# A change to a kernel

A Trainium2 kernel in Tile. Each change is traced through the code before it is run; then its result is given, and at the end why.

## The inputs

From the reference program:

~~~python
D_MODEL = 1024
BATCH = 1
SEQ = 512
DEPTH = 1
CHUNK = 64
D_MIX = D_MODEL
D_RNN = D_MIX // 2
RNN_BLOCKS = 8
RNN_BLOCK = D_RNN // RNN_BLOCKS
CONV_WIDTH = 4
RG_C = 8.0
N_HEADS = 8
HEAD_DIM = 64
D_ATTN = N_HEADS * HEAD_DIM
IDX_HEADS = 8
IDX_DIM = 64
TOPK_KEYS_MAX = 256
Q_BLOCK = 128
N_EXPERTS = 32
TOPK_EXPERTS = 4
D_FF = D_MODEL
SWIGLU_ALPHA = 1.702
SWIGLU_LIMIT = 7.0
MOE_BLOCK = 256
EPS = 1e-6
IN_SPLITS = [D_RNN, D_RNN, D_ATTN, D_ATTN, D_ATTN, IDX_HEADS * IDX_DIM, IDX_DIM, IDX_HEADS]
D_IN = sum(IN_SPLITS)
kernel_name = "hybrid_rglru_dsa_moe_adaln"
_drawn_inputs = setup_inputs
def setup_inputs(seed: int = 0) -> dict:
    key = jax.random.key(seed)
    ks = jax.random.split(key, 26)
    f32 = jnp.float32
    L = DEPTH
    def nrm(k, shape, scale):
        return jax.random.normal(k, shape, f32) * scale
    a_c = jax.random.uniform(ks[12], (L, D_RNN), f32, 0.81, 0.998)
    sig = a_c ** (1.0 / RG_C)
    return {
        "x": nrm(ks[0], (BATCH, SEQ, D_MODEL), 1.0),
        "c": nrm(ks[1], (BATCH, D_MODEL), 1.0),
        "w_ada": nrm(ks[2], (L, D_MODEL, 6 * D_MODEL), 0.5 * D_MODEL ** -0.5),
        "b_ada": nrm(ks[3], (L, 6 * D_MODEL), 0.02),
        "norm1_g": 1.0 + nrm(ks[4], (L, D_MODEL), 0.02),
        "w_in": nrm(ks[5], (L, D_MODEL, D_IN), D_MODEL ** -0.5),
        "conv_w": nrm(ks[6], (L, CONV_WIDTH, D_RNN), CONV_WIDTH ** -0.5),
        "conv_b": nrm(ks[7], (L, D_RNN), 0.02),
        "w_rg_a": nrm(ks[8], (L, RNN_BLOCKS, RNN_BLOCK, RNN_BLOCK), RNN_BLOCK ** -0.5),
        "b_rg_a": nrm(ks[9], (L, D_RNN), 0.02),
        "w_rg_x": nrm(ks[10], (L, RNN_BLOCKS, RNN_BLOCK, RNN_BLOCK), RNN_BLOCK ** -0.5),
        "b_rg_x": nrm(ks[11], (L, D_RNN), 0.02),
        "lru_lambda": jnp.log(sig) - jnp.log1p(-sig),
        "q_norm_g": 1.0 + nrm(ks[13], (L, HEAD_DIM), 0.02),
        "k_norm_g": 1.0 + nrm(ks[14], (L, HEAD_DIM), 0.02),
        "kidx_norm_g": 1.0 + nrm(ks[15], (L, IDX_DIM), 0.02),
        "rg_out_g": 1.0 + nrm(ks[16], (L, D_RNN), 0.02),
        "attn_out_g": 1.0 + nrm(ks[17], (L, D_ATTN), 0.02),
        "w_out": nrm(ks[18], (L, D_MIX, D_MODEL), D_MIX ** -0.5),
        "norm2_g": 1.0 + nrm(ks[19], (L, D_MODEL), 0.02),
        "w_router": nrm(ks[20], (L, D_MODEL, N_EXPERTS), D_MODEL ** -0.5),
        "b_router": nrm(ks[21], (L, N_EXPERTS), 0.01),
        "w1": nrm(ks[22], (L, N_EXPERTS, D_MODEL, 2 * D_FF), D_MODEL ** -0.5),
        "b1": nrm(ks[23], (L, N_EXPERTS, 2 * D_FF), 0.02),
        "w2": nrm(ks[24], (L, N_EXPERTS, D_FF, D_MODEL), D_FF ** -0.5),
        "b2": nrm(ks[25], (L, N_EXPERTS, D_MODEL), 0.02),
    }
def setup_inputs(seed=0):
    import zlib
    import numpy as np
    out = dict(_drawn_inputs(seed))
    spreads = {}
    factors = {'norm1_g': 3.487,
     'conv_b': 3.69,
     'b_rg_a': 8.0,
     'b_rg_x': 8.0,
     'q_norm_g': 8.0,
     'k_norm_g': 8.0,
     'kidx_norm_g': 4.812,
     'rg_out_g': 8.0,
     'attn_out_g': 8.0,
     'norm2_g': 3.954,
     'b_router': 7.618,
     'b1': 8.0,
     'b2': 43.744}
    for name, (base, spread) in spreads.items():
        noise = np.random.default_rng([zlib.crc32(name.encode()), seed]).standard_normal(out[name].shape)
        drawn = base * np.exp(spread * noise) if base else spread * noise
        out[name] = __import__('jax').numpy.asarray(drawn.astype(out[name].dtype))
    for name, factor in factors.items():
        out[name] = (out[name] * factor).astype(out[name].dtype)
    return out
~~~

## The kernel

This version passes the check below. Parts that the changes do not touch are left out, as marked.

~~~python
from contextlib import ExitStack
from functools import partial
import concourse.bass as bass
import concourse.tile as tile
from concourse import mybir
from concourse._compat import with_exitstack
F32 = mybir.dt.float32
F32R = mybir.dt.float32r
BF = mybir.dt.bfloat16
I32 = mybir.dt.int32
AF = mybir.ActivationFunctionType
OP = mybir.AluOpType
AX = mybir.AxisListType
PSUM = bass.MemoryType.PSUM
DRAM = bass.MemoryType.DRAM
S, D, H, HD, E, FF = 512, 1024, 8, 64, 32, 1024
NT = S // 128
KD = D // 128
EPS = 1e-6
NEG = -1.0e30
GONE = -3.0e38
LIMIT = 7.0
GLU_MAX = 6.9999532
CAP = 128
ARENA = 191
SLOT = 16
MAGIC = float(0x5F1FFFF9)
def at(ap, off, dims):
    return bass.AP(tensor=ap.tensor, offset=ap.offset + off, ap=dims)
@with_exitstack
def layer(ctx, tc, x, c, w_ada, b_ada, norm1_g, w_in, conv_w, conv_b, w_rg_a, b_rg_a, w_rg_x, b_rg_x,
# ... lines 32 to 34 left out
    V, A, T, G = nc.vector, nc.scalar, nc.tensor, nc.gpsimd
    dbg = dbg or {}
    def dump(name, t):
        if name in dbg:
            nc.gpsimd.dma_start(dbg[name], t)
    const = ctx.enter_context(tc.tile_pool(name="const", bufs=1))
    dram = ctx.enter_context(tc.tile_pool(name="dram", bufs=1, space=DRAM))
    psp = ctx.enter_context(tc.tile_pool(name="psp", bufs=1, space=PSUM))
    base = (nc.sbuf_usable_end - ARENA * 1024) // 1024 * 1024
    views = {}
    h2_d = dram.tile([S, D], F32, name="h2_d")
    mod_d = dram.tile([4, D], F32, name="mod_d")
    out_rows = out[0]
    bk = [psp.tile([128, 512], F32, name=f"bank{i}") for i in range(8)]
    turn = {}
    def bank(*which):
        n = turn[which] = turn.get(which, -1) + 1
        return bk[which[n % len(which)]]
    def mem(kb, *shape, dt=F32):
        n = 1
        for d in shape:
            n *= d
        key = (kb, n, dt)
        if key not in views:
            assert kb * 1024 % 32 == 0 and kb * 1024 + n * (2 if dt == BF else 4) <= nc.sbuf_usable_end - base
            views[key] = nc.alloc_sbuf_tensor_at(f"mem{len(views)}", [128, n], dt, offset=base + int(kb * 1024)).ap()
        v = views[key]
        if len(shape) > 1:
            names = "abcd"[:len(shape)]
            v = v.rearrange(f"p ({' '.join(names)}) -> p {' '.join(names)}", **dict(zip(names, shape)))
        return v
    def pair(kb, blocks, n, per, src):
        step = per * n / 256
        raw = [mem(kb + step * j, per, n) for j in range(blocks // per)]
        for j, t in enumerate(raw):
            src(t, slice(j * per, j * per + per))
        return raw, [mem(kb + step * j, per, n, dt=F32R) for j in range(blocks // per)]
    R = [SLOT * i for i in range(7)]
# ... lines 73 to 93 left out
    part = mem(R[6], NT, D)
# ... lines 95 to 98 left out
    G.iota(jp, pattern=[[1, 128]], base=0, channel_multiplier=-1)
    ident = const.tile([128, 128], F32)
    V.tensor_scalar(ident, jp, 0.0, None, op0=OP.is_equal)
    later = const.tile([128, 128], BF)
    V.tensor_scalar(later, jp, 0.0, None, op0=OP.is_gt)
    onesb = const.tile([128, 128], BF)
    V.memset(onesb, 1.0)
    ones = const.tile([128, 32], F32)
    V.memset(ones, 1.0)
    slots = const.tile([128, 128], BF)
    G.iota(slots, pattern=[[1, 128]], base=0, channel_multiplier=0, allow_small_or_imprecise_dtypes=True)
    tok = const.tile([128, NT], F32)
    G.iota(tok, pattern=[[128, NT]], base=0, channel_multiplier=1, allow_small_or_imprecise_dtypes=True)
    fold = const.tile([128, E], F32)
# ... lines 113 to 115 left out
    g2r = const.tile([128, D], F32)
    def rstd_of(ss, n, name, t=None):
        if t is None:
            t = const.tile([128, 3, ss.shape[-1]], F32, name=name, tag=name, bufs=2)
# ... lines 120 to 122 left out
        V.tensor_scalar(yi, v.bitcast(I32), 1, None, op0=OP.logical_shift_right)
# ... lines 124 to 128 left out
        return y
    def hilo(hi, lo, src, sub=None):
        A.copy(hi, src)
        (sub or V).tensor_sub(lo, src, hi)
    def mm3(p, ah, al, bh, bl, k, n):
        T.matmul(p, ah, bh, start=(k == 0), stop=False)
        T.matmul(p, al, bh, start=False, stop=False)
        T.matmul(p, ah, bl, start=False, stop=(k == n - 1))
    for i in range(NT):
        nc.sync.dma_start(xn[:, i], x[0, i * 128:(i + 1) * 128, :])
    cc = const.tile([128, KD], F32)
    nc.scalar.dma_start(cc, at(c, 0, [[KD, 128], [1, KD]]))
    bcols = const.tile([128, 3, KD], F32)
# ... lines 142 to 147 left out
    def load_ada(v, k, n):
        t = ada[2 * (1 - v) + k // 4]
        nc.sync.dma_start(t[:, k % 4:k % 4 + n], wa_v[:, k:k + n, v * D:(v + 1) * D])
# ... lines 151 to 155 left out
    for src, n in ((conv_w, 16), (conv_b, 4), (b_rg_a, 4), (b_rg_x, 4), (lru_lambda, 4), (rg_out_g, 4), (attn_out_g, 4)):
        nc.gpsimd.dma_start(sv[r0:r0 + n, :], at(src, 0, [[128, n], [1, 128]]))
        r0 += n
    for src in (q_norm_g, k_norm_g, kidx_norm_g):
        nc.gpsimd.dma_start(sv[r0:r0 + 1, :], at(src, 0, [[0, 1], [0, 2], [1, 64]]))
        r0 += 1
    def load_vki(t, ks):
        nc.sync.dma_start(t[:, :, 0:256], wi_v[:, ks, 2304:2560])
        nc.sync.dma_start(t[:, :, 256:328], wi_v[:, ks, 3072:3144])
    def load_in(kb, c0, n=512):
        return pair(kb, KD, n, 2, lambda t, ks: nc.sync.dma_start(t, wi_v[:, ks, c0:c0 + n]))
    def part_of(t, a, b):
        return [v[:, :, a:b] for v in t[0]], [v[:, :, a:b] for v in t[1]]
    ss = const.tile([128, NT], F32)
# ... lines 170 to 179 left out
    xT = [mem(112 + 2 * k, S) for k in range(4)] + [mem(131.375 + 2 * k, S) for k in range(4)]
# ... lines 181 to 185 left out
    cs = const.tile([128, KD], F32)
    A.activation(cs, cc, AF.Tanh, scale=0.5)
    V.scalar_tensor_tensor(cs, cs, 1.0, cc, op0=OP.add, op1=OP.mult)
# ... lines 189 to 200 left out
    A1 = const.tile([128, KD], F32)
    B1 = const.tile([128, KD], F32)
# ... lines 203 to 211 left out
    svt = const.tile([128, 43], F32)
# ... lines 213 to 223 left out
    coef = const.tile([128, 4], F32)
    A.activation(coef, svt[:, 28:32], AF.Exp, scale=-1.0)
    A.activation(coef, coef, AF.Ln, bias=1.0)
    V.tensor_scalar(coef, coef, -4.0, None, op0=OP.mult)
    npiece = [0]
    def split_in(raw, low, sub=None):
        npiece[0] += 1
        hi = mem(whi_at[(npiece[0] + 1) % 2], KD, raw[0].shape[2], dt=F32R)
        for q in range(4):
            hilo(hi[:, 2 * q:2 * q + 2], low[q], raw[q], sub)
        return hi, lambda k: low[k // 2][:, k % 2]
    def tok_piece(t, evac, sub=None):
        n = t[0][0].shape[2]
        hi, lo = split_in(*t, sub)
        for i in range(NT):
            p = bank(0, 1)
            sl = slice(i * 128, (i + 1) * 128)
            for k in range(KD):
                mm3(p[:, :n], hh[:, k, sl], hl[:, k, sl], hi[:, k, :], lo(k), k, KD)
            evac(i, p)
    def ch_piece(t, evac, b0, sub=None):
        hi, lo = split_in(*t, sub)
        for b in range(2):
            p = bank(0, 1)
            sl = slice(b * 128, (b + 1) * 128)
            for k in range(KD):
                mm3(p, hi[:, k, sl], lo(k)[:, sl], hh[:, k, :], hl[:, k, :], k, KD)
            evac(b0 + b, p)
    def halves(piece, t, evac, sub=None):
        for a in range(2):
            piece(part_of(t, 256 * a, 256 * a + 256), *evac(a), sub)
    def ev_vki(i, p):
        A.copy(zv[:, i, 256:512], p[:, 0:256])
        A.copy(kiwi[:, i, :], p[:, 256:328])
    def ev_tok(z, c0):
        return lambda i, p: A.copy(z[:, i, c0:c0 + 256], p[:, :256])
    def ev_qi(b, p):
        a, o = 2 * b, 2 * b + 1
        A.copy(qiT[0:64, a, :], p[0:64])
        V.tensor_sub(qiT[64:128, a, :], p[0:64], qiT[0:64, a, :])
        A.copy(qiT[64:128, o, :], p[64:128])
        V.tensor_sub(qiT[0:64, o, :], p[64:128], qiT[64:128, o, :])
    def ev_xr(b, p):
        A.copy(xrp[:, b, 3:], p)
    def ev_xg(b, p):
        A.copy(gx[:, b, :], p)
    hi, lo = split_in(*w_vki)
    ps = [bk[j] for j in (0, 1, 4, 5)]
    for third in range(2):
# ... lines 273 to 283 left out
    ssk = const.tile([128, NT], F32)
# ... lines 285 to 292 left out
    A.activation(kih, p, AF.Copy, scale=gki)
    V.scalar_tensor_tensor(kil, p, gki, kih, op0=OP.mult, op1=OP.subtract)
    wis = const.tile([128, NT, H], F32)
# ... lines 296 to 313 left out
    m8s = [[const.tile([128, 8], F32, name=f"m8{i}{j}") for j in range(2)] for i in range(1, NT)]
    def select(i, r):
        sc, m8 = mask[i], m8s[i - 1][r % 2]
        V.max(m8, sc)
        V.match_replace(sc, m8, sc, GONE)
        if r == 15:
            V.tensor_scalar(sc, sc, 0.5 * GONE, NEG, op0=OP.is_gt, op1=OP.mult)
# ... lines 321 to 323 left out
    def load_bd():
        G.memset(bd, 0.0)
        for g, w in enumerate((w_rg_a, w_rg_x)):
            for s in range(2):
                nc.sync.dma_start(bd[s * 64:(s + 1) * 64, g, :, s * 64:(s + 1) * 64],
                                    w[0, s::2].rearrange("b i j -> i b j"))
# ... lines 330 to 338 left out
        A.activation(m, pr, AF.Tanh, scale=0.5, bias=bra(b))
        A.activation(pi, pi, AF.Tanh, scale=0.5, bias=brx(b))
        V.scalar_tensor_tensor(u, pi, 1.0, u, op0=OP.add, op1=OP.mult)
        A.activation(a, m, AF.Exp, scale=coef[:, b:b + 1], bias=coef[:, b:b + 1])
        A.activation(m, m, AF.Tanh, scale=coef[:, b:b + 1], bias=coef[:, b:b + 1])
        A.activation(pr, a, AF.Square)
        V.scalar_tensor_tensor(m, pr, 1.0, m, op0=OP.add, op1=OP.mult)
    def rg_out():
        A.activation(rg_m, rg_m, AF.Sqrt, scale=-0.25)
        A.activation(gx, gx, AF.Gelu_apprx_tanh)
        for b in range(4):
            G.tensor_mul(rg_u[:, b], rg_u[:, b], rg_m[:, b])
            V.tensor_tensor_scan(yR[:, b], xrp[:, b, 3:], rg_u[:, b], 0.0, OP.mult, OP.add)
            G.tensor_mul(yR[:, b], gx[:, b], yR[:, b])
# ... lines 353 to 379 left out
    w_xg = load_in(R[2], 512)
    halves(ch_piece, w_xr, lambda a: (ev_xr, 2 * a), G)
    w_k = load_in(R[0], 1536)
    modulate(1)
    for b in range(4):
        rg_in(b)
    halves(ch_piece, w_xg, lambda a: (ev_xg, 2 * a), G)
    rg_out()
    brt = const.tile([128, E], F32)
    nc.scalar.dma_start(brt, at(b_router, 0, [[0, 128], [1, E]]))
    nc.scalar.dma_start(wrt, w_router[0].rearrange("(p k) e -> p k e", k=KD))
    b1h = const.tile([128, FF], F32R)
    b1f = mem(174.75, FF)
    for q in range(2):
        for s in range(2):
            nc.scalar.dma_start(b1f[64 * q + 32 * s:64 * q + 32 * s + 32], b1[0, :, q * FF:(q + 1) * FF])
    b1o = b1f.rearrange("p (f two) -> p f two", two=2)[:, :, 1]
    V.tensor_scalar(b1o, b1o, 1.0, None, op0=OP.add)
    A.copy(b1h, b1f)
    for q in range(2):
        s = slice(64 * q + 32, 64 * q + 64)
        V.tensor_sub(b1h[s], b1f[s], b1h[s])
# ... lines 402 to 405 left out
    def norm_heads(z, name, kb, tmp):
        sa = const.tile([128, NT * H], F32, name="sa" + name)
        for i in range(NT):
            sq = tmp[i % 2].rearrange("p (h d) -> p h d", h=H)
            A.activation(sq, z[:, i].rearrange("p (h d) -> p h d", h=H), AF.Square)
            V.reduce_sum(sa[:, i * H:(i + 1) * H], sq, axis=AX.X)
        return rstd_of(sa, HD, name, mem(kb, 3, NT * H)).rearrange("p (i h) -> p i h", i=NT)
    def prep_k(pr, r):
# ... lines 414 to 425 left out
    def prep_q(pr):
        p = bank(4, 5)
        for i in range(NT):
            T.transpose(p[:, i * 128:(i + 1) * 128], zq[:, i, pr * 128:(pr + 1) * 128], ident)
        for s in range(2):
            a, b = slice(64 * s, 64 * s + 64), slice(64 - 64 * s, 128 - 64 * s)
            h = 2 * pr + s
            A.activation(qT[a, h, :], p[a], AF.Copy, scale=gq[a])
            V.scalar_tensor_tensor(qT[b, h, :], p[a], gq[a], qT[a, h, :], op0=OP.mult, op1=OP.subtract)
    def rows_of(t, v):
        nc.sync.dma_start(t, at(mod_d, v * D, [[0, 128], [1, D]]))
    def split_out(a, kb, g):
        raw, low = wo[a]
        hi = mem(kb, 4, D, dt=F32R)
        for b in range(4):
            G.tensor_mul(raw[b][:, 0], raw[b][:, 0], g1r)
            A.activation(hi[:, b], raw[b][:, 0], AF.Copy, scale=g(b))
            V.scalar_tensor_tensor(low[b][:, 0], raw[b][:, 0], g(b), hi[:, b], op0=OP.mult, op1=OP.subtract)
        return hi, [v[:, 0] for v in low]
    ssA = const.tile([128, NT], F32)
# ... lines 446 to 462 left out
    def rg_out_tile(i, r, wh, wl):
        for n in range(2):
            p = bank(0, 1)
            ns = slice(n * 512, (n + 1) * 512)
            for b in range(4):
                sl = slice(i * 128, (i + 1) * 128)
                mm3(p, mh[:, b, sl], ml[:, b, sl], wh[:, b, ns], wl[b][:, ns], b, 4)
            V.scalar_tensor_tensor(part[:, i, ns], p, r[:, i:i + 1], part[:, i, ns], op0=OP.mult, op1=OP.add)
# ... lines 471 to 478 left out
    def load_wo(a):
        wo[a] = pair(R[2 * a], 4, D, 1, lambda t, bs: nc.sync.dma_start(t, wo_v[:, 4 * a + bs.start:4 * a + bs.stop]))
# ... lines 481 to 494 left out
    def attend(i):
# ... lines 496 to 498 left out
        sums = const.tile([128, 2, H], F32, name="sums", tag="sums", bufs=2)
        for h in range(H):
# ... lines 501 to 506 left out
            P, PT = Ps[natt[0] % 4], PTs[natt[0] % 4]
            low = const.tile([128, 1], F32, name="low", tag="low", bufs=4)
# ... lines 509 to 520 left out
    selb = const.tile([128, NT, E], BF)
    gts = const.tile([128, NT, E], F32)
    c0 = const.tile([128, E], F32)
    def router_weights():
        cols = const.tile([128, 2, KD], F32, name="cols2")
        for j in range(2):
            nc.sync.dma_start(cols[:, j, :], at(mod_d, (1 + j) * D, [[KD, 128], [1, KD]]))
        p = bank(7)
        for k in range(KD):
            T.matmul(p[:, :E], cols[:, 1, k:k + 1].to_broadcast([128, 128]), wrt[:, k, :], start=(k == 0), stop=(k == KD - 1))
        V.tensor_add(c0, p[:, :E], brt)
        V.tensor_mul(wrt, wrt, cols[:, 0, :, None].to_broadcast([128, KD, E]))
    def mix_tile(i, wh, wl):
        y = yB[:, i]
        ssB = const.tile([128, 1], F32, name="ssB", tag="ssB", bufs=2)
        A.activation(sqB, y, AF.Square, accum_out=ssB)
# ... lines 537 to 539 left out
        for b in range(4):
            T.transpose(p[:, b], y[:, b * 128:(b + 1) * 128], ident)
        hilo(bh, bl, p)
        o = part[:, i]
        for n in range(2):
            p = bank(0, 1)
            ns = slice(n * 512, (n + 1) * 512)
            for b in range(4):
                mm3(p, bh[:, b], bl[:, b], wh[:, b, ns], wl[b][:, ns], b, 4)
            V.scalar_tensor_tensor(o[:, ns], p, r, o[:, ns], op0=OP.mult, op1=OP.add)
        nc.sync.dma_start(out_rows[i * 128:(i + 1) * 128, :], o)
    def router_tile(i):
        o = part[:, i]
        x2T = mem(112 + 4 * (i % 2), KD, 128)
        h2 = mem(172 + 4 * (i % 2), D)
        for q in range(2):
            p = bank(4, 5)
            for k in range(4):
                T.transpose(p[:, k * 128:(k + 1) * 128], o[:, 4 * q + k::KD], ident)
            A.copy(x2T[:, 4 * q:4 * q + 4, :], p.rearrange("p (k t) -> p k t", k=4))
        ss2 = const.tile([128, 1], F32, name="ss2", tag="ss2", bufs=2)
        A.activation(h2, o, AF.Square, accum_out=ss2)
        p = bank(7)
        for k in range(KD):
            T.matmul(p[:, :E], x2T[:, k, :], wrt[:, k, :], start=(k == 0), stop=(k == KD - 1))
        r = rstd_of(ss2, D, "r2")
        lg = const.tile([128, E], F32, name="lgr", tag="lgr", bufs=2)
        V.scalar_tensor_tensor(lg, p[:, :E], r, c0, op0=OP.mult, op1=OP.add)
        if "logits" in dbg:
            nc.gpsimd.dma_start(dbg["logits"][i * 128:(i + 1) * 128, :], lg)
        m8 = const.tile([128, 12], F32, name="m8r", tag="m8r", bufs=2)
        V.max(m8[:, 0:8], lg)
        V.tensor_scalar(m8[:, 8:12], m8[:, 0:4], -1.0, None, op0=OP.mult)
        V.memset(m8[:, 4:8], 3.0e38)
        mr = const.tile([128, E], F32, name="mr", tag="mr", bufs=2)
        V.match_replace(mr, m8[:, 0:8], lg, GONE)
        V.tensor_scalar(selb[:, i, :], mr, 0.5 * GONE, None, op0=OP.is_lt)
        st = const.tile([128, 6], F32, name="str", tag="str", bufs=2)
        A.activation(st[:, 2:6], m8[:, 0:4], AF.Exp, bias=m8[:, 8:9], accum_out=st[:, 0:1])
        A.activation(lg, lg, AF.Exp, bias=m8[:, 8:9])
        for q in range(2):
            ns = slice(q * 512, (q + 1) * 512)
            V.scalar_tensor_tensor(h2[:, ns], o[:, ns], r, A2r[:, ns], op0=OP.mult, op1=OP.mult)
            (V if q else G).tensor_add(h2[:, ns], h2[:, ns], sh2r[:, ns])
        nc.sync.dma_start(h2_d[i * 128:(i + 1) * 128, :], h2)
        V.reciprocal(st[:, 1:2], st[:, 0:1])
        V.scalar_tensor_tensor(gts[:, i, :], lg, st[:, 1:2], selb[:, i, :], op0=OP.mult, op1=OP.mult)
# ... lines 587 to 605 left out
    pos = const.tile([128, NT, E], F32)
    pay = const.tile([128, NT, E, 5], BF)
# ... lines 608 to 631 left out
    cnt = const.tile([128, E], F32)
    pc = bank(2, 3)
    for j in range(NT):
        T.matmul(pc[:, :E], onesb, selb[:, j, :], start=(j == 0), stop=(j == NT - 1))
    V.tensor_copy(cnt, pc[:, :E])
    dump("gts", gts)
    dump("pos", pos)
    idx_all = const.tile([128, E], I32)
    gate_all = const.tile([128, E], F32)
    xgs = [mem(144, D), mem(112, D), mem(R[4], D)]
    ah, al = mem(116, KD, CAP, dt=F32R), mem(120, KD, CAP, dt=F32R)
    xhl = [(mem(124 + 8 * j, KD, CAP, dt=F32R), mem(128 + 8 * j, KD, CAP, dt=F32R)) for j in range(2)]
    act = mem(140, FF)
    hib = [mem(148 + 8 * j, 2 * FF, dt=F32R) for j in range(4)]
    y = mem(183, D)
    nhi = [0]
    nslot = [0]
    def hi_buf():
        nhi[0] += 1
        return hib[nhi[0] % 4]
    order = (0, 1, 3, 2, 5, 4, 6)
    def wslot(blocks, n, per, src):
        nslot[0] += 1
        return pair(R[order[(nslot[0] - 1) % 7]], blocks, n, per, lambda t, ks: nc.sync.dma_start(t, src(ks)))
    def route(e0, n, place=None, load=None):
        place = place or (lambda i, e: pos[:, i, e:e + 1])
        load = load or (lambda i, e: pay[:, i, e, :])
        p = bank(4, 5)
        for e in range(e0, e0 + n):
            oh = mem(181 + e % 2, NT, CAP, dt=BF)
            for i in range(NT):
                V.tensor_scalar(oh[:, i, :], slots, place(i, e), None, op0=OP.is_equal)
            for i in range(NT):
                T.matmul(p[:, (e - e0) * 8:(e - e0) * 8 + 5], oh[:, i, :], load(i, e),
                         start=(i == 0), stop=(i == NT - 1))
        v = const.tile([128, 8, 5], F32, name="rtv", tag="rtv", bufs=2)
        V.tensor_copy(v[:, :n], p[:, :8 * n].rearrange("p (n c) -> p n c", c=8)[:, :, 0:5])
        V.scalar_tensor_tensor(idx_all[:, e0:e0 + n], v[:, :n, 0], 128.0, v[:, :n, 1], op0=OP.mult, op1=OP.add)
        V.tensor_add(v[:, :n, 2], v[:, :n, 2], v[:, :n, 3])
        V.tensor_add(gate_all[:, e0:e0 + n], v[:, :n, 2], v[:, :n, 4])
    def gather(e, to):
        G.indirect_dma_start(out=xgs[to], out_offset=None, in_=h2_d,
                             in_offset=bass.IndirectOffsetOnAxis(ap=idx_all[:, e:e + 1], axis=0))
    def turn_x(e, frm):
        xh, xl = xhl[e % 2]
        for q in range(2):
            p = bank(4, 5).rearrange("p (k t) -> p k t", k=4)
            for k in range(4):
                T.transpose(p[:, k, :], xgs[frm][:, 4 * q + k::KD], ident)
            hilo(xh[:, 4 * q:4 * q + 4], xl[:, 4 * q:4 * q + 4], p)
    w1_v = w1[0].rearrange("e (p k) n -> e p k n", k=KD)
    w2_v = w2[0].rearrange("e (p k) n -> e p k n", k=KD)
    def pick(e, q, sel):
        V.tensor_add(sel, ident[:, 64 * q + e:64 * q + e + 1].to_broadcast([128, CAP]),
                     ident[:, 64 * q + 32 + e:64 * q + 33 + e].to_broadcast([128, CAP]))
    def up_third(pu, xh, k, lo):
        for n in range(4):
            T.matmul(pu[n], xh[:, k, :], lo[:, n * 512:(n + 1) * 512], start=False, stop=(k == KD - 1))
    def down_third(py, k, lo):
        for m in range(2):
            for n in range(2):
                T.matmul(py[n], ah[:, k + m, :], lo[:, m * D + n * 512:m * D + (n + 1) * 512], start=False,
                         stop=(k + m == KD - 1))
    def up(e, pick=pick, src=lambda e: w1_v[e]):
        xh, xl = xhl[e % 2]
        pu = bk[0:4]
        for q in range(2):
            sel = mem(180 + 0.5 * q, CAP, dt=F32R)
            pick(e, q, sel)
            for n in range(2):
                T.matmul(pu[2 * q + n], sel, b1h[:, n * 512:(n + 1) * 512], start=True, stop=False)
        for q in range(4):
            raw, low = wslot(2, 2 * FF, 1, lambda ks: src(e)[:, 2 * q + ks.start:2 * q + ks.stop, :])
            for j in range(2):
                k = 2 * q + j
                hi, lo = hi_buf(), low[j][:, 0]
                A.copy(hi, raw[j][:, 0])
                if k in (2, 6):
                    G.tensor_sub(lo, raw[j][:, 0], hi)
                else:
                    V.tensor_sub(lo, raw[j][:, 0], hi)
                for n in range(4):
                    T.matmul(pu[n], xh[:, k, :], hi[:, n * 512:(n + 1) * 512], start=False, stop=False)
                for n in range(4):
                    T.matmul(pu[n], xl[:, k, :], hi[:, n * 512:(n + 1) * 512], start=False, stop=False)
                if k:
                    third()
                third = partial(up_third, pu, xh, k, lo)
        third()
        for n in range(4):
            u = pu[n].rearrange("p (f two) -> p f two", two=2)
            sl = slice(n * 256, (n + 1) * 256)
            A.activation(act[:, sl], u[:, :, 0], AF.Gelu_apprx_sigmoid)
            V.tensor_scalar(u[:, :, 1], u[:, :, 1], LIMIT + 1.0, 1.0 - LIMIT, op0=OP.min, op1=OP.max)
            V.scalar_tensor_tensor(act[:, sl], act[:, sl], GLU_MAX, u[:, :, 1], op0=OP.min, op1=OP.mult)
    def turn_act(e):
        for q in range(2):
            p = bank(4, 5).rearrange("p (k t) -> p k t", k=4)
            for k in range(4):
                T.transpose(p[:, k, :], act[:, 4 * q + k::KD], ident)
            hilo(ah[:, 4 * q:4 * q + 4], al[:, 4 * q:4 * q + 4], p)
    def down(e, pick=pick, src=lambda e: w2_v[e]):
        py = bk[0:2] if e == E - 1 else bk[6:8]
        sel = mem(191, CAP, dt=F32R)
        pick(e, 0, sel)
        for n in range(2):
            T.matmul(py[n], sel[0:64], b2h[0:64, n * 512:(n + 1) * 512], start=True, stop=False)
        for q in range(2):
            raw, low = wslot(4, D, 2, lambda ks: src(e)[:, 4 * q + ks.start:4 * q + ks.stop, :])
            for j in range(2):
                r, lo = [v[j].rearrange("p m n -> p (m n)") for v in (raw, low)]
                hi = hi_buf()
                A.copy(hi, r)
                V.tensor_sub(lo, r, hi)
                for m in range(2):
                    k = 4 * q + 2 * j + m
                    sl = [slice(m * D + n * 512, m * D + (n + 1) * 512) for n in range(2)]
                    for n in range(2):
                        T.matmul(py[n], ah[:, k, :], hi[:, sl[n]], start=False, stop=False)
                    for n in range(2):
                        T.matmul(py[n], al[:, k, :], hi[:, sl[n]], start=False, stop=False)
                if q + j:
                    third()
                third = partial(down_third, py, 4 * q + 2 * j, lo)
        third()
        for n in range(2):
            sl = slice(n * 512, (n + 1) * 512)
            V.scalar_tensor_tensor(y[:, sl], py[n], gate_all[:, e:e + 1], g2r[:, sl], op0=OP.mult, op1=OP.mult)
        G.indirect_dma_start(out=out_rows, out_offset=bass.IndirectOffsetOnAxis(ap=idx_all[:, e:e + 1], axis=0),
                             in_=y, in_offset=None, compute_op=OP.add)
    b2h = mem(187, D, dt=F32R)
    b2f = mem(183, D)
    for j in range(2):
        nc.scalar.dma_start(b2f[32 * j:32 * j + 32], b2[0])
    A.copy(b2h[0:64], b2f[0:64])
    V.tensor_sub(b2h[32:64], b2f[32:64], b2h[32:64])
# ... lines 768 to 773 left out
    for e in range(E):
        if e % 4 == 1 and e + 3 < E:
            route(e + 3, 4)
        up(e)
        if e + 1 < E:
            turn_x(e + 1, (e + 1) % 2)
        if e + 3 < E:
            gather(e + 3, (e + 1) % 2)
        if e:
            down(e - 1)
        turn_act(e)
    down(E - 1)
    nb = const.tile([128, E], F32)
    upto = const.tile([128, E], F32)
    wk = mem(112, E)
    ones_e = mem(112.25, E)
    V.memset(ones_e, 1.0)
    V.tensor_scalar(nb, cnt, float(CAP), None, op0=OP.is_gt)
    for j in range(2, S // CAP):
        V.tensor_scalar(wk, cnt, float(j * CAP), None, op0=OP.is_gt)
        V.tensor_add(nb, nb, wk)
    V.tensor_tensor_scan(upto, ones_e, nb, 0.0, OP.mult, OP.add)
    more = const.tile([128, 1], I32)
    V.tensor_copy(more, upto[:, E - 1:E])
    now = const.tile([128, 1], F32)
    V.memset(now, 0.0)
    half = const.tile([128, 2], F32)
    V.memset(half, 0.0)
    V.memset(half[0:64, 0:1], 1.0)
    V.memset(half[64:128, 1:2], 1.0)
    blocks = nc.values_load(more[0:1, 0:1], min_val=0, max_val=S * 4 // (CAP + 1))
    with tc.For_i(0, blocks, 1):
        col = const.tile([128, 4], F32)
        ei = const.tile([128, 1], I32)
        hot = mem(112.5, E)
        V.tensor_scalar(wk, upto, now, None, op0=OP.is_le)
        V.reduce_sum(col[:, 0:1], wk, axis=AX.X)
        V.tensor_mul(wk, wk, nb)
        V.reduce_sum(col[:, 1:2], wk, axis=AX.X)
        V.tensor_sub(col[:, 2:3], col[:, 1:2], now)
        V.tensor_scalar(col[:, 2:3], col[:, 2:3], -1.0, float(CAP), op0=OP.add, op1=OP.mult)
        V.tensor_scalar(now, now, 1.0, None, op0=OP.add)
        V.tensor_copy(ei, col[:, 0:1])
        V.tensor_scalar(hot, slots[:, 0:E], col[:, 0:1], None, op0=OP.is_equal)
        V.tensor_mul(wk, hot, fold)
        V.reduce_sum(col[:, 3:4], wk, axis=AX.X)
        posE = mem(113, NT)
        payE = mem(113.5, NT, 5, dt=BF)
        for i in range(NT):
            V.tensor_mul(wk, hot, pos[:, i, :])
            V.reduce_sum(posE[:, i:i + 1], wk, axis=AX.X)
            for m in range(5):
                V.tensor_mul(wk, hot, pay[:, i, :, m])
                V.reduce_sum(col[:, 1:2], wk, axis=AX.X)
                V.tensor_copy(payE[:, i, m:m + 1], col[:, 1:2])
        V.tensor_scalar(posE, posE, col[:, 2:3], None, op0=OP.add)
        ev = nc.values_load(ei[0:1, 0:1], engines=[mybir.EngineType.SP], min_val=0, max_val=E - 1)
        def pick_e(e, q, sel):
            V.tensor_scalar(col[:, 1:2], half[:, q:q + 1], col[:, 3:4], None, op0=OP.mult)
            V.tensor_copy(sel, col[:, 1:2].to_broadcast([128, CAP]))
        route(0, 1, lambda i, e: posE[:, i:i + 1], lambda i, e: payE[:, i, :])
        gather(0, 0)
        turn_x(0, 0)
        up(0, pick_e, lambda e: w1[0, bass.ds(ev, 1)].rearrange("e (p k) n -> p (e k) n", k=KD))
        turn_act(0)
        down(0, pick_e, lambda e: w2[0, bass.ds(ev, 1)].rearrange("e (p k) n -> p (e k) n", k=KD))
_INS = ['x', 'c', 'w_ada', 'b_ada', 'norm1_g', 'w_in', 'conv_w', 'conv_b', 'w_rg_a', 'b_rg_a', 'w_rg_x', 'b_rg_x',
        'lru_lambda', 'q_norm_g', 'k_norm_g', 'kidx_norm_g', 'rg_out_g', 'attn_out_g', 'w_out', 'norm2_g',
        'w_router', 'b_router', 'w1', 'b1', 'w2', 'b2']
def kernel(**inputs):
    import numpy as np
    import concourse.bacc as bacc
    from concourse.bass_utils import run_bass_kernel_spmd
    nc = bacc.Bacc("TRN2", target_bir_lowering=False, num_devices=1)
    arrays, args = {}, []
    for name in _INS:
        a = np.ascontiguousarray(inputs[name])
        arrays[f"in_{name}_dram"] = a
        args.append(nc.dram_tensor(f"in_{name}_dram", a.shape, mybir.dt.from_np(a.dtype), kind="ExternalInput").ap())
    args.append(nc.dram_tensor("out_0_dram", (1, S, D), F32, kind="ExternalOutput").ap())
# ... lines 854 to 858 left out
~~~

## The check

Each version is built for the chip and then run in the instruction-level simulator with its race detector on. The run must end, and the outputs must be finite and agree with the reference within bounds. A version can fail by a data race, a semaphore race, a deadlock, NaN or inf, wrong values, a read of memory that it has not written, or a refusal by the build. The simulator fills memory that was never written with NaN and refuses most reads of bytes that still belong to an earlier tile. Tile gives a tile its slot at its first write; tiles of one tag take their slots in the order in which the code first writes them, while other ready work may be reordered; a deadlock over slots is found when the kernel is built.

## Change 1, to the kernel above

~~~diff
--- before.py
+++ after.py
@@ -388,17 +388,11 @@
     brt = const.tile([128, E], F32)
     nc.scalar.dma_start(brt, at(b_router, 0, [[0, 128], [1, E]]))
     nc.scalar.dma_start(wrt, w_router[0].rearrange("(p k) e -> p k e", k=KD))
-    b1h = const.tile([128, FF], F32R)
-    b1f = mem(174.75, FF)
-    for q in range(2):
-        for s in range(2):
-            nc.scalar.dma_start(b1f[64 * q + 32 * s:64 * q + 32 * s + 32], b1[0, :, q * FF:(q + 1) * FF])
-    b1o = b1f.rearrange("p (f two) -> p f two", two=2)[:, :, 1]
+    b1q = const.tile([128, 512], F32)
+    for n in range(4):
+        nc.scalar.dma_start(b1q[32 * n:32 * n + 32], b1[0, :, n * 512:(n + 1) * 512])
+    b1o = b1q.rearrange("p (f two) -> p f two", two=2)[:, :, 1]
     V.tensor_scalar(b1o, b1o, 1.0, None, op0=OP.add)
-    A.copy(b1h, b1f)
-    for q in range(2):
-        s = slice(64 * q + 32, 64 * q + 64)
-        V.tensor_sub(b1h[s], b1f[s], b1h[s])
     w_v = load_in(R[1], 2048, 256)
     dump("gx", gx)
     dump("xr", xrp)
@@ -547,7 +541,6 @@
             for b in range(4):
                 mm3(p, bh[:, b], bl[:, b], wh[:, b, ns], wl[b][:, ns], b, 4)
             V.scalar_tensor_tensor(o[:, ns], p, r, o[:, ns], op0=OP.mult, op1=OP.add)
-        nc.sync.dma_start(out_rows[i * 128:(i + 1) * 128, :], o)
     def router_tile(i):
         o = part[:, i]
         x2T = mem(112 + 4 * (i % 2), KD, 128)
@@ -636,23 +629,58 @@
     V.tensor_copy(cnt, pc[:, :E])
     dump("gts", gts)
     dump("pos", pos)
+    NB, BT = CAP // 32, 32
     idx_all = const.tile([128, E], I32)
-    gate_all = const.tile([128, E], F32)
-    xgs = [mem(144, D), mem(112, D), mem(R[4], D)]
-    ah, al = mem(116, KD, CAP, dt=F32R), mem(120, KD, CAP, dt=F32R)
-    xhl = [(mem(124 + 8 * j, KD, CAP, dt=F32R), mem(128 + 8 * j, KD, CAP, dt=F32R)) for j in range(2)]
-    act = mem(140, FF)
-    hib = [mem(148 + 8 * j, 2 * FF, dt=F32R) for j in range(4)]
-    y = mem(183, D)
-    nhi = [0]
+    idx_h = const.tile([128, 2, E], I32)
+    gate_h = const.tile([128, 2, E], F32)
+    nblk = const.tile([128, E], F32)
+    wk0 = const.tile([128, E], F32)
+    pows = const.tile([128, 8], F32)
+    packed = const.tile([128, E // 8], F32)
+    packi = const.tile([128, E // 8], I32)
+    spread = const.tile([128, 2, 2, 2, BT], F32)
+    mvec = const.tile([128, 1], F32)
+    xgs = [mem(144, D), mem(112, D), mem(116, D)]
+    xTs = [mem(124 + 4 * j, KD, CAP) for j in range(2)]
+    aT = mem(132, NB, 2, 128)
+    biasb = [mem(136 + 2 * j, 512) for j in range(2)]
+    act = mem(140, NB, 256)
+    ys = [mem(120 + 2 * j, 512) for j in range(2)]
+    g2h = mem(187, 512)
+    b2f = mem(183, D)
+    gT = mem(189, S)
     nslot = [0]
-    def hi_buf():
-        nhi[0] += 1
-        return hib[nhi[0] % 4]
-    order = (0, 1, 3, 2, 5, 4, 6)
-    def wslot(blocks, n, per, src):
+    slots_at = (R[0], R[1], R[3], R[2], R[5], R[4], R[6], 148, 164)
+    out_half = out_rows.rearrange("s (m n) -> (s m) n", m=2)
+    V.tensor_scalar(nblk, cnt, float(BT), None, op0=OP.is_gt)
+    for j in range(2, NB):
+        V.tensor_scalar(wk0, cnt, float(j * BT), None, op0=OP.is_gt)
+        V.tensor_add(nblk, nblk, wk0)
+    for j in range(8):
+        G.memset(pows[:, j:j + 1], float(4 ** j))
+    V.tensor_mul(nblk.rearrange("p (g j) -> p g j", j=8), nblk.rearrange("p (g j) -> p g j", j=8),
+                 pows[:, None, :].to_broadcast([128, E // 8, 8]))
+    V.reduce_sum(packed, nblk.rearrange("p (g j) -> p g j", j=8), axis=AX.X)
+    V.tensor_copy(packi, packed)
+    for m in range(2):
+        G.tensor_copy(spread[:, :, :, m, :], ident.rearrange("p (r b t) -> p r b t", r=2, b=2))
+    for j in range(4):
+        G.memset(mvec[32 * j:32 * j + 32], float(j % 2))
+    for j in range(2):
+        nc.scalar.dma_start(g2h[64 * j:64 * j + 64, :], at(mod_d, 3 * D, [[512, 2], [0, 32], [1, 512]]))
+    codes = {}
+    def arm_of(e):
+        g, j = e // 8, e % 8
+        if g not in codes:
+            codes[g] = nc.values_load(packi[0:1, g:g + 1], engines=[mybir.EngineType.PE], min_val=0, max_val=4 ** 8 - 1)
+        return {mybir.EngineType.PE: (codes[g] >> (2 * j)) & 3}
+    def wslot(blocks, n, src):
         nslot[0] += 1
-        return pair(R[order[(nslot[0] - 1) % 7]], blocks, n, per, lambda t, ks: nc.sync.dma_start(t, src(ks)))
+        kb = slots_at[(nslot[0] - 1) % len(slots_at)]
+        t = [mem(kb + 8 * j, blocks, n) for j in range(2)]
+        for j in range(2):
+            nc.sync.dma_start(t[j], src(j))
+        return t
     def route(e0, n, place=None, load=None):
         place = place or (lambda i, e: pos[:, i, e:e + 1])
         load = load or (lambda i, e: pay[:, i, e, :])
@@ -665,124 +693,118 @@
                 T.matmul(p[:, (e - e0) * 8:(e - e0) * 8 + 5], oh[:, i, :], load(i, e),
                          start=(i == 0), stop=(i == NT - 1))
         v = const.tile([128, 8, 5], F32, name="rtv", tag="rtv", bufs=2)
+        tg = const.tile([128, 2, 8], F32, name="rtg", tag="rtg", bufs=2)
+        G.memset(tg, 0.0)
         V.tensor_copy(v[:, :n], p[:, :8 * n].rearrange("p (n c) -> p n c", c=8)[:, :, 0:5])
-        V.scalar_tensor_tensor(idx_all[:, e0:e0 + n], v[:, :n, 0], 128.0, v[:, :n, 1], op0=OP.mult, op1=OP.add)
+        V.scalar_tensor_tensor(tg[:, 0, :n], v[:, :n, 0], 128.0, v[:, :n, 1], op0=OP.mult, op1=OP.add)
+        V.tensor_copy(idx_all[:, e0:e0 + n], tg[:, 0, :n])
         V.tensor_add(v[:, :n, 2], v[:, :n, 2], v[:, :n, 3])
-        V.tensor_add(gate_all[:, e0:e0 + n], v[:, :n, 2], v[:, :n, 4])
+        V.tensor_add(tg[:, 1, :n], v[:, :n, 2], v[:, :n, 4])
+        p = bank(4, 5)
+        for r in range(2):
+            T.matmul(p[:, 16 * r:16 * r + 16], spread[:, r].rearrange("p b m t -> p (b m t)"),
+                     tg.rearrange("p c e -> p (c e)"), start=True, stop=True)
+        u = p[:, 0:32].rearrange("p (r c e) -> p r c e", r=2, c=2)
+        V.tensor_scalar(idx_h[:, :, e0:e0 + n], u[:, :, 0, :n], 2.0, mvec, op0=OP.mult, op1=OP.add)
+        V.tensor_copy(gate_h[:, :, e0:e0 + n], u[:, :, 1, :n])
     def gather(e, to):
         G.indirect_dma_start(out=xgs[to], out_offset=None, in_=h2_d,
                              in_offset=bass.IndirectOffsetOnAxis(ap=idx_all[:, e:e + 1], axis=0))
     def turn_x(e, frm):
-        xh, xl = xhl[e % 2]
         for q in range(2):
             p = bank(4, 5).rearrange("p (k t) -> p k t", k=4)
             for k in range(4):
                 T.transpose(p[:, k, :], xgs[frm][:, 4 * q + k::KD], ident)
-            hilo(xh[:, 4 * q:4 * q + 4], xl[:, 4 * q:4 * q + 4], p)
+            (V.tensor_copy if q else A.copy)(xTs[e % 2][:, 4 * q:4 * q + 4], p)
+    def bias(e, cols):
+        p = bank(4, 5)
+        for n in range(4):
+            T.matmul(p[32 * n:32 * n + 32, :], cols(n).to_broadcast([128, 32]), b1q, start=True, stop=True)
+        A.copy(biasb[e % 2], p)
     w1_v = w1[0].rearrange("e (p k) n -> e p k n", k=KD)
-    w2_v = w2[0].rearrange("e (p k) n -> e p k n", k=KD)
-    def pick(e, q, sel):
-        V.tensor_add(sel, ident[:, 64 * q + e:64 * q + e + 1].to_broadcast([128, CAP]),
-                     ident[:, 64 * q + 32 + e:64 * q + 33 + e].to_broadcast([128, CAP]))
-    def up_third(pu, xh, k, lo):
+    w2_v = w2[0].rearrange("e (n p c) d -> e p n c d", n=4, c=2)
+    def load_up(src):
+        return [t for q in range(4) for t in wslot(1, 2 * FF, lambda j: src[:, 2 * q + j:2 * q + j + 1, :])]
+    def load_down(src):
+        return [t for q in range(2) for t in wslot(2, D, lambda j: src[:, 2 * q + j])]
+    def up_blocks(e, w, blocks):
+        xT = xTs[e % 2]
+        for k in range(KD):
+            for b in range(blocks):
+                for n in range(4):
+                    T.matmul(bk[b][32 * n:32 * n + 32, :], xT[:, k, BT * b:BT * b + BT], w[k][:, 0, n * 512:(n + 1) * 512],
+                             start=(k == 0), stop=(k == KD - 1))
+    def glu(e):
+        for b in range(NB):
+            V.tensor_add(bk[b], bk[b], biasb[e % 2])
+            u = bk[b].rearrange("p (f two) -> p f two", two=2)
+            A.activation(act[:, b], u[:, :, 0], AF.Gelu_apprx_sigmoid)
+            V.tensor_scalar(u[:, :, 1], u[:, :, 1], LIMIT + 1.0, 1.0 - LIMIT, op0=OP.min, op1=OP.max)
+            V.scalar_tensor_tensor(act[:, b], act[:, b], GLU_MAX, u[:, :, 1], op0=OP.min, op1=OP.mult)
+    def turn_act():
+        for r in range(2):
+            p = bank(4, 5).rearrange("p (b c t) -> p b c t", b=2, c=2)
+            for b in range(2):
+                for c in range(2):
+                    T.transpose(p[:, b, c], act[:, 2 * r + b, c::2], ident)
+            (V.tensor_copy if r else A.copy)(aT[:, 2 * r:2 * r + 2], p)
+    def down_pairs(w, pairs):
         for n in range(4):
-            T.matmul(pu[n], xh[:, k, :], lo[:, n * 512:(n + 1) * 512], start=False, stop=(k == KD - 1))
-    def down_third(py, k, lo):
-        for m in range(2):
+            for c in range(2):
+                for r in range(pairs):
+                    for b in range(2):
+                        for m in range(2):
+                            o = 64 * b + 32 * m
+                            T.matmul(bk[6 + r][o:o + 32, :], aT[:, 2 * r + b, c, BT * n:BT * n + BT],
+                                     w[n][:, c, m * 512:(m + 1) * 512], start=(n + c == 0), stop=(n + c == 4))
+    def add_out(e):
+        for r in range(2):
+            V.scalar_tensor_tensor(ys[r], bk[6 + r], gate_h[:, r, e:e + 1], g2h, op0=OP.mult, op1=OP.mult)
+            G.indirect_dma_start(out=out_half, out_offset=bass.IndirectOffsetOnAxis(ap=idx_h[:, r, e:e + 1], axis=0),
+                                 in_=ys[r], in_offset=None, compute_op=OP.add)
+    def gated_bias():
+        nc.scalar.dma_start(b2f[0:E], b2[0])
+        V.tensor_mul(b2f[0:E], b2f[0:E], g2r[0:E])
+        p = bank(2, 3)
+        for i in range(NT):
+            T.transpose(p[0:E, i * 128:(i + 1) * 128], gts[:, i, :], ident)
+        A.copy(gT[0:E], p[0:E])
+        for i in range(NT):
             for n in range(2):
-                T.matmul(py[n], ah[:, k + m, :], lo[:, m * D + n * 512:m * D + (n + 1) * 512], start=False,
-                         stop=(k + m == KD - 1))
-    def up(e, pick=pick, src=lambda e: w1_v[e]):
-        xh, xl = xhl[e % 2]
-        pu = bk[0:4]
-        for q in range(2):
-            sel = mem(180 + 0.5 * q, CAP, dt=F32R)
-            pick(e, q, sel)
-            for n in range(2):
-                T.matmul(pu[2 * q + n], sel, b1h[:, n * 512:(n + 1) * 512], start=True, stop=False)
-        for q in range(4):
-            raw, low = wslot(2, 2 * FF, 1, lambda ks: src(e)[:, 2 * q + ks.start:2 * q + ks.stop, :])
-            for j in range(2):
-                k = 2 * q + j
-                hi, lo = hi_buf(), low[j][:, 0]
-                A.copy(hi, raw[j][:, 0])
-                if k in (2, 6):
-                    G.tensor_sub(lo, raw[j][:, 0], hi)
-                else:
-                    V.tensor_sub(lo, raw[j][:, 0], hi)
-                for n in range(4):
-                    T.matmul(pu[n], xh[:, k, :], hi[:, n * 512:(n + 1) * 512], start=False, stop=False)
-                for n in range(4):
-                    T.matmul(pu[n], xl[:, k, :], hi[:, n * 512:(n + 1) * 512], start=False, stop=False)
-                if k:
-                    third()
-                third = partial(up_third, pu, xh, k, lo)
-        third()
-        for n in range(4):
-            u = pu[n].rearrange("p (f two) -> p f two", two=2)
-            sl = slice(n * 256, (n + 1) * 256)
-            A.activation(act[:, sl], u[:, :, 0], AF.Gelu_apprx_sigmoid)
-            V.tensor_scalar(u[:, :, 1], u[:, :, 1], LIMIT + 1.0, 1.0 - LIMIT, op0=OP.min, op1=OP.max)
-            V.scalar_tensor_tensor(act[:, sl], act[:, sl], GLU_MAX, u[:, :, 1], op0=OP.min, op1=OP.mult)
-    def turn_act(e):
-        for q in range(2):
-            p = bank(4, 5).rearrange("p (k t) -> p k t", k=4)
-            for k in range(4):
-                T.transpose(p[:, k, :], act[:, 4 * q + k::KD], ident)
-            hilo(ah[:, 4 * q:4 * q + 4], al[:, 4 * q:4 * q + 4], p)
-    def down(e, pick=pick, src=lambda e: w2_v[e]):
-        py = bk[0:2] if e == E - 1 else bk[6:8]
-        sel = mem(191, CAP, dt=F32R)
-        pick(e, 0, sel)
-        for n in range(2):
-            T.matmul(py[n], sel[0:64], b2h[0:64, n * 512:(n + 1) * 512], start=True, stop=False)
-        for q in range(2):
-            raw, low = wslot(4, D, 2, lambda ks: src(e)[:, 4 * q + ks.start:4 * q + ks.stop, :])
-            for j in range(2):
-                r, lo = [v[j].rearrange("p m n -> p (m n)") for v in (raw, low)]
-                hi = hi_buf()
-                A.copy(hi, r)
-                V.tensor_sub(lo, r, hi)
-                for m in range(2):
-                    k = 4 * q + 2 * j + m
-                    sl = [slice(m * D + n * 512, m * D + (n + 1) * 512) for n in range(2)]
-                    for n in range(2):
-                        T.matmul(py[n], ah[:, k, :], hi[:, sl[n]], start=False, stop=False)
-                    for n in range(2):
-                        T.matmul(py[n], al[:, k, :], hi[:, sl[n]], start=False, stop=False)
-                if q + j:
-                    third()
-                third = partial(down_third, py, 4 * q + 2 * j, lo)
-        third()
-        for n in range(2):
-            sl = slice(n * 512, (n + 1) * 512)
-            V.scalar_tensor_tensor(y[:, sl], py[n], gate_all[:, e:e + 1], g2r[:, sl], op0=OP.mult, op1=OP.mult)
-        G.indirect_dma_start(out=out_rows, out_offset=bass.IndirectOffsetOnAxis(ap=idx_all[:, e:e + 1], axis=0),
-                             in_=y, in_offset=None, compute_op=OP.add)
-    b2h = mem(187, D, dt=F32R)
-    b2f = mem(183, D)
-    for j in range(2):
-        nc.scalar.dma_start(b2f[32 * j:32 * j + 32], b2[0])
-    A.copy(b2h[0:64], b2f[0:64])
-    V.tensor_sub(b2h[32:64], b2f[32:64], b2h[32:64])
+                p = bank(2, 3)
+                ns = slice(n * 512, (n + 1) * 512)
+                T.matmul(p, gT[0:E, i * 128:(i + 1) * 128], b2f[0:E, ns], start=True, stop=True)
+                V.tensor_add(part[:, i, ns], part[:, i, ns], p)
+            nc.scalar.dma_start(out_rows[i * 128:(i + 1) * 128, :], part[:, i])
     route(0, 1)
     gather(0, 2)
     route(1, 3)
     turn_x(0, 2)
     gather(1, 1)
     gather(2, 0)
-    for e in range(E):
+    gated_bias()
+    ident_cols = lambda e: lambda n: ident[:, 32 * n + e:32 * n + e + 1]
+    bias(0, ident_cols(0))
+    for e in range(E + 1):
+        if e < E:
+            w = load_up(w1_v[e])
+            for arm in tc.Switch(arm_of(e), NB):
+                up_blocks(e, w, arm + 1)
+            glu(e)
         if e % 4 == 1 and e + 3 < E:
             route(e + 3, 4)
-        up(e)
         if e + 1 < E:
             turn_x(e + 1, (e + 1) % 2)
+            bias(e + 1, ident_cols(e + 1))
         if e + 3 < E:
             gather(e + 3, (e + 1) % 2)
         if e:
-            down(e - 1)
-        turn_act(e)
-    down(E - 1)
+            w = load_down(w2_v[e - 1])
+            for arm in tc.Switch(arm_of(e - 1), NB):
+                down_pairs(w, arm // 2 + 1)
+            add_out(e - 1)
+        if e < E:
+            turn_act()
     nb = const.tile([128, E], F32)
     upto = const.tile([128, E], F32)
     wk = mem(112, E)
@@ -797,13 +819,14 @@
     V.tensor_copy(more, upto[:, E - 1:E])
     now = const.tile([128, 1], F32)
     V.memset(now, 0.0)
-    half = const.tile([128, 2], F32)
-    V.memset(half, 0.0)
-    V.memset(half[0:64, 0:1], 1.0)
-    V.memset(half[64:128, 1:2], 1.0)
+    quart = const.tile([128, 4], F32)
+    V.memset(quart, 0.0)
+    for n in range(4):
+        V.memset(quart[32 * n:32 * n + 32, n:n + 1], 1.0)
     blocks = nc.values_load(more[0:1, 0:1], min_val=0, max_val=S * 4 // (CAP + 1))
     with tc.For_i(0, blocks, 1):
         col = const.tile([128, 4], F32)
+        sel = const.tile([128, 4], F32)
         ei = const.tile([128, 1], I32)
         hot = mem(112.5, E)
         V.tensor_scalar(wk, upto, now, None, op0=OP.is_le)
@@ -817,6 +840,7 @@
         V.tensor_scalar(hot, slots[:, 0:E], col[:, 0:1], None, op0=OP.is_equal)
         V.tensor_mul(wk, hot, fold)
         V.reduce_sum(col[:, 3:4], wk, axis=AX.X)
+        V.tensor_scalar(sel, quart, col[:, 3:4], None, op0=OP.mult)
         posE = mem(113, NT)
         payE = mem(113.5, NT, 5, dt=BF)
         for i in range(NT):
@@ -828,15 +852,15 @@
                 V.tensor_copy(payE[:, i, m:m + 1], col[:, 1:2])
         V.tensor_scalar(posE, posE, col[:, 2:3], None, op0=OP.add)
         ev = nc.values_load(ei[0:1, 0:1], engines=[mybir.EngineType.SP], min_val=0, max_val=E - 1)
-        def pick_e(e, q, sel):
-            V.tensor_scalar(col[:, 1:2], half[:, q:q + 1], col[:, 3:4], None, op0=OP.mult)
-            V.tensor_copy(sel, col[:, 1:2].to_broadcast([128, CAP]))
         route(0, 1, lambda i, e: posE[:, i:i + 1], lambda i, e: payE[:, i, :])
         gather(0, 0)
         turn_x(0, 0)
-        up(0, pick_e, lambda e: w1[0, bass.ds(ev, 1)].rearrange("e (p k) n -> p (e k) n", k=KD))
-        turn_act(0)
-        down(0, pick_e, lambda e: w2[0, bass.ds(ev, 1)].rearrange("e (p k) n -> p (e k) n", k=KD))
+        bias(0, lambda n: sel[:, n:n + 1])
+        up_blocks(0, load_up(w1[0, bass.ds(ev, 1)].rearrange("e (p k) n -> p (e k) n", k=KD)), NB)
+        glu(0)
+        turn_act()
+        down_pairs(load_down(w2[0, bass.ds(ev, 1)].rearrange("e (n p c) d -> p (e n) c d", n=4, c=2)), 2)
+        add_out(0)
 _INS = ['x', 'c', 'w_ada', 'b_ada', 'norm1_g', 'w_in', 'conv_w', 'conv_b', 'w_rg_a', 'b_rg_a', 'w_rg_x', 'b_rg_x',
         'lru_lambda', 'q_norm_g', 'k_norm_g', 'kidx_norm_g', 'rg_out_g', 'attn_out_g', 'w_out', 'norm2_g',
         'w_router', 'b_router', 'w1', 'b1', 'w2', 'b2']
~~~

### Trace

1. Hunks in order.
- H1: `b1h`/`b1f` become `b1q` [128,512], with partition 32n+e holding `b1[e, 512n:512n+512]` and +1 on odd columns.
- H2: the store of `o` to `out_rows` leaves `mix_tile`.
- H3: new const tiles, new `mem` views (`xTs`, `aT`, `biasb`, `act`, `ys`, `g2h`, `gT`), packed arm codes, nine weight slots.
- H4: `route` gains a `spread` matmul. New `bias`, `up_blocks` (banks 0-3), `glu`, `down_pairs` (banks 6-7), `add_out`, `gated_bias`. The expert loop runs under `tc.Switch`.
- H5-H7: the overflow loop uses `quart`, `sel` and the new functions.

2. Space. The removed `b1h` frees 4 KiB of `const`. New: `b1q` 2 KiB, `spread` 2·2·2·32·4 = 1 KiB, and small tiles, so there is little net growth. The highest new view is `gT`, 189+2 = 191 KiB = 195584 bytes. `base` is rounded down from `sbuf_usable_end - 191*1024`, so at least 195584 bytes are available and the assert holds. The views run: slots 0-112, `xgs` 112-120, `ys` 120-124, `xTs` 124-132, `aT` 132-136, `biasb` 136-140, `act` 140-144, `xgs[0]` 144-148, slots 148-180, `oh` 181-183, `b2f` 183-187, `g2h` 187-189. None overlap.

3. Is `part` (R[6], 96-112 KiB) overwritten before it is stored? `gated_bias()` reads and stores every `part[:, i]` before the loop. Slot index 6 is R[6], first loaded by the seventh `wslot` call. Calls 1-4 are `load_up(0)` and 5-8 are `load_up(1)`, because `if e:` skips the down at e=0. The passing `order` also ended on R[6], after `mix_tile` stored `part`. The new load is traced after the new store, through differently shaped views of the same bytes. The printed lines do not show how the builder orders such views, so this remains a risk and not a finding. With H2, `out_rows` gets its base from `gated_bias`, traced before the first `add_out`.

4. Slot rotation. Each expert uses 4+2 slots of 9. In trip e=1 the up takes indices 4-7 and the down takes 8 and 0. In trip e=2 the up takes 1-4 and the down takes 5 and 6. All four up slots are live together and distinct.

5. Arm codes. `nblk` is the count of (cnt>32), (cnt>64), (cnt>96), so 0..3. The packed value is at most 4^8-1 = 65535, exact in fp32. The blocks run are arm+1 and the pairs run are arm//2+1. For cnt=70: arm 2, 3 blocks, 2 pairs. The mean count is 512·4/32 = 64, so arms below 3 are common.

6. Skipped blocks. `glu` processes all four banks regardless of the arm. Do unrun banks hold unwritten data? Banks 0-1 were written in full by `ch_piece`, and banks 2-3 in full by the `gated_bias` matmuls `T.matmul(p, gT..., b2f...)`, which alternate between 2 and 3 over [128,512]. The stale values are finite. Odd columns are clamped, even columns only gain a bias each trip, and `act` is capped by `GLU_MAX`. The gate of an unused slot is 0, since `gts` is multiplied by `selb`, so the product is 0. For `bk[7]` when pair 1 is skipped: the router wrote only `[:, :E]`, and whether `attend` or `scores` fill banks 6-7 is left out. A read of unwritten columns there is possible if expert 0 has at most 64 tokens.

7. Layouts.
- Up: `bk[b][32n+t, j]` is slot 32b+t, column 512n+j. `bias` selects row 32n+e through `ident[:, 32n+e]`, which matches.
- `act[32n+t, b, f]` is feature 256n+f. Transposing `c::2` gives partition p as feature 256n+2p+c and column 32n+t.
- `w2_v` "(n p c)" has row 256n+2p+c. `load_down` gives `w[2q+j]` = n. These agree.
- `spread[p,r,b,m,t]` = ident[p, 64r+32b+t], so output partition 64b+32m+t gets slot 64r+32b+t, as `o = 64*b+32*m` places it.
- `mvec` = j%2 = m, and `idx_h` = 2·token+m into `out_half`.
- `g2h` partitions run 0-31 m=0, 32-63 m=1, repeated. That reads row 3 of `mod_d`; the source of `g2r` is left out.

8. Zero regions. The Trainium skill, page "PSUM — Partial Sum Buffer", says a first matmul clears bits over its bank only on the quadrants it writes. In `up_blocks` and `down_pairs` each group owns one quadrant of a bank, so the interleaved starts do not disturb one another. In `route`, the r=1 start clears the bits of r=0's columns, but that group is already complete and only the bits go.

9. Flags in `up_blocks`: `start=(k == 0), stop=(k == KD - 1)`, eight steps, closed at the last.

10. Flags in `down_pairs`: `start=(n + c == 0), stop=(n + c == 4)`, with n in 0..3 and c in 0..1. The sums run (0,0)=0, (0,1)=1, (1,0)=1, (1,1)=2, (2,0)=2, (2,1)=3, (3,0)=3, (3,1)=4. Could 4 be missed, or met early? It occurs only at (3,1), the last step, and 0 occurs only at (0,0). The group is correct.

11. Duplicate scatter indices. If empty slots all had token 0, their rows would be 0 or 1 and would repeat within one `add_out` DMA. The Trainium skill, page "DMA: Bandwidth & Descriptors", says a repeated index keeps one writer's addend. Pair r=1 empties sit in a separate DMA from r=0. A real token 0 in a DMA with such empties could then lose its addend. The contents of `pay`, which decide what empties carry, are left out. The two DMAs of one expert both write `out_half`, which Tile orders as writes to one tensor.

12. Operand legality.
- New matmuls use fp32 on both sides and outputs start at partitions 0/32/64/96.
- `V.tensor_add(bk[b], bk[b], biasb)` has one PSUM input.
- The G work (`memset`, `tensor_copy`) is SBUF only. `G.memset(mvec[32j:32j+32])` starts on quadrants.
- `idx_h` is I32, written from PSUM with an fp32 pointer scalar.
- `tg` is zeroed before its full read.
- `bias` fills all four quadrants before `A.copy`.
- The `g2h` DMA pairs an SBUF [64,512] destination with a DRAM source [2,32,512], equal in element count. The passing `sv` load `[[0,1],[0,2],[1,64]]` splits only the free dim, so it does not show this split of partitions.

13. `tc.Switch` with a PE-only index. The arms contain only `T.matmul`, and `codes[g]` is loaded for PE alone. Other engines wait on matmul counts that differ by arm, and the weights load outside the arm. How the builder balances that, the Trainium skill does not say. The arms all read `w` and `xT` in full k range, so waits on loads are the same in each arm. At most four code registers are live at once, which is modest.

14. Overflow loop. `sel[p,n]` = `quart[p,n]`·`fold[p,ev]`. The writer of `fold` is left out; the use matches the old `pick_e`, which needed `fold[p,e]` = (p mod 32 == e). `wk`, `hot` and `posE` share bytes with `xgs[1]`, but the loop gathers into `xgs[0]`. `col[:, 3:4]` is written just before `sel`.

15. Weighing. No printed line gives a fault certain on every schedule: the layouts agree and the stop flag closes. The possible faults, in order of being met, are a build refusal over `Switch` or the `g2h` DMA, then an unordered load onto R[6], then a read of unwritten `bk[7]` columns when a pair is skipped. The riskiest new access is `glu` reading banks its arm skipped, closed by the full-bank writes in `gated_bias` and the zero gate in `add_out`. The forecast is a pass, with moderate confidence.

Verdict before the run: it passes the check (chance of passing: 57 in 100).

### Result

The version passed the check.

## Why change 1 passed

A near version read memory that it had not written, or went out of bounds:

~~~text
RuntimeError: Attempt to read data for sbuf tensor rtg_3079 (id: 259) accessed memory that's partially uninitialized
~~~

From that version to this one:

~~~diff
--- before.py
+++ after.py
@@ -695,4 +695,5 @@
         v = const.tile([128, 8, 5], F32, name="rtv", tag="rtv", bufs=2)
         tg = const.tile([128, 2, 8], F32, name="rtg", tag="rtg", bufs=2)
+        G.memset(tg, 0.0)
         V.tensor_copy(v[:, :n], p[:, :8 * n].rearrange("p (n c) -> p n c", c=8)[:, :, 0:5])
         V.scalar_tensor_tensor(tg[:, 0, :n], v[:, :n, 0], 128.0, v[:, :n, 1], op0=OP.mult, op1=OP.add)
~~~

The place that the near version shows to be fragile is the new tile `tg` in `route`, shape [128, 2, 8]. VectorE writes only `tg[:, 0, :n]` and `tg[:, 1, :n]`, and the calls use n = 1, 3 or 4, never 8. The `spread` matmul takes `tg.rearrange("p c e -> p (c e)")`, all 16 columns, as its moving operand. In `route(0, 1)` VectorE writes 2 of the 16 columns, and at most 8 in any call.

`G.memset(tg, 0.0)` writes the rest first. The rule comes from the check and the message: in most reads, every byte that an instruction reads must have been written under that tile, whether or not the result is used. Without the memset the run stopped on `rtg_3079`, "partially uninitialized". `rtg` is the name of `tg`. The message does not name the reader. It is likely the matmul, since the only other read, `tg[:, 0, :n]`, covers written columns.

The passing kernel's `v` is also partly written, but it is read only at `:n`. On a chip the extra columns would feed only outputs beyond `u[:, :, 0, :n]` and `u[:, :, 1, :n]`, which nothing reads (not run).

The trace in hindsight. The forecast was right. Step 12 held the deciding line, "`tg` is zeroed before its full read", though step 15 named `glu` as the riskiest access instead. Steps 7 and 10 closed the layouts and flags.

One clause is wrong, and it does not touch the verdict. Step 13 says that the arms all read `xT`, but the down arms read `aT`, and an arm with one pair reads only half of it; that each arm reads all of `w` stands.

Steps 6, 7, 11 and 14 rested on left-out lines (writers of banks 6-7, `g2r`, `pos`, `pay`, `fold`); steps 3 and 13 rested on builder behaviour not shown.

The result settles that the build accepts `tc.Switch` and the `g2h` DMA. For these inputs in the simulator, it also settles that the R[6] load raised no race and `bk[7]` no unwritten read.

To carry over. When a change adds a tile that is filled through a slice such as `:n` and then passed whole to a matmul, compare the columns written with the columns read for each value of n, and find the line that writes the remainder before the read.
